# A change to a kernel

A Trainium2 kernel in Tile. Each change is traced through the code before it is run; then its result is given, and at the end why.

## The inputs

From the reference program:

~~~python
D_MODEL = 2048
BATCH = 1
SEQ = 512
DEPTH = 1
D_HGRN = D_MODEL // 2
HGRN_HEAD_DIM = 128
HGRN_HEADS = D_HGRN // HGRN_HEAD_DIM
D_CONV = D_MODEL - D_HGRN
D_MIX = D_HGRN + D_CONV
CONV_WIDTH = 3
CHUNK = 64
D_FF = -(-8 * D_MODEL // (3 * 256)) * 256
EPS = 1e-6
SPLIT_SIZES = (D_HGRN, D_HGRN, D_HGRN, D_HGRN, D_HGRN, D_CONV, D_CONV, D_CONV)
D_IN_PROJ = sum(SPLIT_SIZES)
SPLIT_OFFSETS = [int(o) for o in np.cumsum(SPLIT_SIZES)[:-1]]
kernel_name = "bidir_hgrn2_shortconv_hybrid"
_drawn_inputs = setup_inputs
def setup_inputs(seed: int = 0) -> dict:
    key = jax.random.key(seed)
    ks = jax.random.split(key, 12)
    f32 = jnp.float32
    nrm = lambda k, shape, fan_in: jax.random.normal(k, shape, f32) * (fan_in ** -0.5)
    return {
        "x": jax.random.normal(ks[0], (BATCH, SEQ, D_MODEL), f32),
        "attn_norm_w": 1.0 + 0.02 * jax.random.normal(ks[1], (DEPTH, D_MODEL), f32),
        "w_in": nrm(ks[2], (DEPTH, D_MODEL, D_IN_PROJ), D_MODEL),
        "lb_fwd": 0.1 * jax.random.normal(ks[3], (DEPTH, D_HGRN), f32),
        "lb_bwd": 0.1 * jax.random.normal(ks[4], (DEPTH, D_HGRN), f32),
        "hgrn_norm_w": 1.0 + 0.02 * jax.random.normal(ks[5], (DEPTH, D_HGRN), f32),
        "conv_w": nrm(ks[6], (DEPTH, CONV_WIDTH, D_CONV), CONV_WIDTH),
        "w_out": nrm(ks[7], (DEPTH, D_MIX, D_MODEL), D_MIX),
        "ffn_norm_w": 1.0 + 0.02 * jax.random.normal(ks[8], (DEPTH, D_MODEL), f32),
        "w_gate_up": nrm(ks[9], (DEPTH, D_MODEL, 2 * D_FF), D_MODEL),
        "w_down": nrm(ks[10], (DEPTH, D_FF, D_MODEL), D_FF),
        "final_norm_w": 1.0 + 0.02 * jax.random.normal(ks[11], (D_MODEL,), f32),
    }
def setup_inputs(seed=0):
    import zlib
    import numpy as np
    out = dict(_drawn_inputs(seed))
    spreads = {}
    factors = {'hgrn_norm_w': 7.588, 'ffn_norm_w': 4.744, 'final_norm_w': 2.903}
    for name, (base, spread) in spreads.items():
        noise = np.random.default_rng([zlib.crc32(name.encode()), seed]).standard_normal(out[name].shape)
        drawn = base * np.exp(spread * noise) if base else spread * noise
        out[name] = __import__('jax').numpy.asarray(drawn.astype(out[name].dtype))
    for name, factor in factors.items():
        out[name] = (out[name] * factor).astype(out[name].dtype)
    return out
~~~

## The kernel

This version passes the check below.

~~~python
import math
from contextlib import ExitStack
import concourse.bass as bass
import concourse.tile as tile
from concourse import mybir
F32 = mybir.dt.float32
F32R = mybir.dt.float32r
I32 = mybir.dt.int32
AF = mybir.ActivationFunctionType
ALU = mybir.AluOpType
PSUM = bass.MemoryType.PSUM
DRAM = bass.MemoryType.DRAM
P = 128
T = 512
DM = 2048
KT = DM // P
NH = 8
NCV = 8
DFF = 5632
FT = DFF // P
EPS = 1e-6
KBLOCKS = [16, 16, 12]
H = T // 2
QW = 8 * P
RAWB, HLB = 4, 5
SPN, TPN, HPN = 39, 8, 18
C_ATT, C_LBF, C_LBB, C_HN, C_CV, C_FFN, C_FIN = 0, 16, 24, 32, 40, 64, 80
NSM = 96
def vap(t, off, dims):
    a = t[:]
    return bass.AP(a.tensor, a.offset + off, [list(a.ap[0])] + [list(d) for d in dims])
class K:
    def __init__(self, ctx, tc):
        self.tc, self.nc, self.ctx = tc, tc.nc, ctx
        self.n = 0
        self.const = self.pool(ctx, "const", 1)
        self.wp = self.pool(ctx, "wp", 3)
        self.dp = self.pool(ctx, "dp", 1, DRAM)
    def pool(self, ctx, name, bufs, space=None, **kw):
        if space is not None:
            kw["space"] = space
        return ctx.enter_context(self.tc.tile_pool(name=name, bufs=bufs, **kw))
    def nm(self, s):
        self.n += 1
        return f"{s}_{self.n}"
    def slot(self, dt=F32, pool=None):
        return (pool or self.tp).tile([P, T], dt, tag="s", name=self.nm("s"))
    def bank(self, tag):
        return self.ps.tile([P, T], F32, tag=tag, name=self.nm(tag), bufs=self.banks[tag])
    def constants(self, small):
        nc = self.nc
        c = self.const
        self.mhalf = c.tile([P, 4], F32, name="mhalf")
        nc.vector.memset(self.mhalf, -0.5)
        warm = c.tile([P, 4], F32, name="warm")
        nc.scalar.activation(warm, self.mhalf, AF.Sigmoid)
        self.sm = c.tile([P, NSM], F32, name="sm")
        nc.scalar.dma_start(out=self.sm, in_=small)
        self.ones = c.tile([P, P], F32, name="ones")
        nc.gpsimd.memset(self.ones, 1.0)
        self.ident = c.tile([P, P], F32, name="ident")
        self.block_diag(self.ident, 1)
    def block_diag(self, e, B):
        nc = self.nc
        n = P // B
        nc.gpsimd.affine_select(e, self.ones, [[-B, n], [0, B]], ALU.is_ge, 0.0, 0, 1)
        nc.gpsimd.affine_select(e, e, [[B, n], [0, B]], ALU.is_ge, 0.0, B - 1, -1)
    def rec_constants(self, pool):
        nc = self.nc
        self.masks = []
        prev = self.ident
        for lb in range(7):
            if lb < 6:
                e = pool.tile([P, P], F32, tag="eq", name=f"eq{lb}", bufs=2)
                self.block_diag(e, 2 << lb)
            else:
                e = self.ones
            m = pool.tile([P, P], I32, name=f"mask{lb}")
            nc.vector.tensor_tensor(out=m, in0=e, in1=prev, op=ALU.subtract)
            self.masks.append(m)
            prev = e
        d = pool.tile([P, 16], F32, name="lb_d")
        lb = self.sm[:, C_LBF:C_LBF + 16]
        nc.vector.tensor_tensor(out=d, in0=lb, in1=lb, op=ALU.subtract)
        base = pool.tile([P, 16], F32, name="lb_base")
        nc.vector.memset(base, math.e)
        ex = pool.tile([P, 16], F32, name="lb_e")
        nc.gpsimd.tensor_tensor(out=ex, in0=base, in1=d, op=ALU.pow)
        rs = pool.tile([P, 16], F32, name="lb_r")
        nc.vector.reciprocal(out=rs, in_=ex)
        nc.vector.tensor_tensor(out=ex, in0=ex, in1=rs, op=ALU.mult)
        self.lb = pool.tile([P, 16], F32, name="lb")
        nc.vector.tensor_tensor(out=self.lb, in0=ex, in1=ex, op=ALU.subtract)
        self.omlb = pool.tile([P, 16], F32, name="omlb")
        nc.vector.tensor_scalar(out=self.omlb, in0=self.lb, scalar1=-1.0, scalar2=1.0,
                                op0=ALU.mult, op1=ALU.add)
    def sub(self, out, a, b):
        self.nc.vector.tensor_tensor(out=out, in0=a, in1=b, op=ALU.subtract)
    def add(self, out, a, b):
        self.nc.vector.tensor_tensor(out=out, in0=a, in1=b, op=ALU.add)
    def mul(self, out, a, b):
        self.nc.vector.tensor_tensor(out=out, in0=a, in1=b, op=ALU.mult)
    def split(self, hi, lo, src):
        self.nc.scalar.copy(hi, src)
        self.sub(lo, src, hi.bitcast(F32))
    def split_scaled(self, hi, lo, src, w):
        self.nc.scalar.activation(hi, src, AF.Copy, scale=w)
        self.nc.vector.scalar_tensor_tensor(out=lo, in0=src, scalar=w, in1=hi.bitcast(F32),
                                            op0=ALU.mult, op1=ALU.subtract)
    def hl(self, src, w=None, pool=None):
        pool = pool or self.sp
        hi, lo = self.slot(F32R, pool), self.slot(F32R, pool)
        if w is None:
            self.split(hi, lo, src)
        else:
            self.split_scaled(hi, lo, src, w)
        return hi, lo
    def load(self, dram, n=DM, pieces=1):
        raw = self.wp.tile([P, DM], F32, tag="raw", name=self.nm("raw"), bufs=RAWB)
        c = n // pieces
        for i in range(pieces):
            s = slice(i * c, (i + 1) * c)
            self.nc.sync.dma_start(out=raw[:, s], in_=dram[:, s])
        return raw
    def wsplit(self, src, n=QW, pieces=1):
        hi = self.wp.tile([P, QW], F32R, tag="hi", name=self.nm("hi"), bufs=HLB)
        lo = self.wp.tile([P, QW], F32R, tag="lo", name=self.nm("lo"), bufs=HLB)
        c = n // pieces
        for i in range(pieces):
            s = slice(i * c, (i + 1) * c)
            self.split(hi[:, s], lo[:, s], src[:, s])
        return hi, lo
    def weights(self, dram, n=DM, pieces=1):
        raw = self.load(dram, n, pieces)
        p = max(1, pieces * QW // n)
        return [self.wsplit(raw[:, c:min(c + QW, n)], min(QW, n - c), p) for c in range(0, n, QW)]
    def mm3(self, out, ahi, alo, bhi, blo, start, stop, **kw):
        mm = self.nc.tensor.matmul
        mm(out, ahi, bhi, start=start, stop=False, **kw)
        mm(out, ahi, blo, start=False, stop=False, **kw)
        mm(out, alo, bhi, start=False, stop=stop, **kw)
    def gemm(self, ws, act, t0=0, tn=T, tick=None):
        ps = self.bank("g")
        n = len(act)
        for k in range(n):
            hi, lo = ws[k // 8]
            s = slice((k % 8) * P, (k % 8 + 1) * P)
            ah, al = act[k]
            self.mm3(ps[:, :tn], hi[:, s], lo[:, s], ah[:, t0:t0 + tn], al[:, t0:t0 + tn],
                     k == 0, k == n - 1)
            if tick and k in (3, 7, 11, 15):
                tick()
        return ps
    def rstd(self, sq, n, tn=T):
        for r in self.rstd_steps(sq, n, tn):
            pass
        return r
    def rstd_steps(self, sq, n, tn=T, over=None):
        nc = self.nc
        g = tn // P
        ps = self.bank("m")
        for i in range(g):
            nc.tensor.matmul(ps[:, i:i + 1], sq[:, i * P:(i + 1) * P], self.ones[:, 0:1],
                             start=True, stop=True)
        ms = self.const.tile([P, 4], F32, tag="rs_ms", name=self.nm("ms"), bufs=2)
        nc.vector.tensor_scalar(out=ms[:, :g], in0=ps[:, :g], scalar1=1.0 / n, scalar2=EPS,
                                op0=ALU.mult, op1=ALU.add)
        rc = self.const.tile([P, 4], F32, tag="rs_rc", name=self.nm("rc"), bufs=2)
        nc.gpsimd.tensor_tensor(out=rc[:, :g], in0=ms[:, :g], in1=self.mhalf[:, :g], op=ALU.pow)
        if over is not None:
            nc.vector.reciprocal(out=ms[:, :g], in_=over[:, :g])
            self.mul(rc[:, :g], rc[:, :g], ms[:, :g])
        diag = self.slot()
        nc.vector.tensor_tensor(
            out=vap(diag, 0, [[P, g], [1, P]]), in0=vap(self.ident, 0, [[0, g], [1, P]]),
            in1=vap(rc, 0, [[1, g], [0, P]]), op=ALU.mult)
        yield
        pb = self.bank("m")
        nc.tensor.matmul(pb[:, :tn], self.ones, diag[:, :tn], start=True, stop=True)
        yield rc, pb
    def stationary(self, Kt, B):
        kc = self.slot()
        self.nc.scalar.copy(vap(kc, 0, [[2 * B, T // (2 * B)], [B, 2], [1, B]]),
                            vap(Kt, 0, [[2 * B, T // (2 * B)], [T + B, 2], [1, B]]))
        return kc
    def recurrence(self, q, Kt, T1, V, res):
        nc = self.nc
        rp = self.rp
        Qt = rp.tile([P, 2, T], F32, tag="Q", name=self.nm("Q"))
        self.mul(Qt[:, 0, :], q, T1[:, 1, :])
        self.mul(Qt[:, 1, :], q, T1[:, 0, :])
        A = rp.tile([P, 4, T], F32, tag="A", name=self.nm("A"))
        kd = self.slot()
        self.add(kd, Kt[:, 0, :], Kt[:, 1, :])
        self.mul(kd, kd, q)
        kc = self.stationary(Kt, 1)
        yield
        yield
        dc = self.bank("m")
        for g in range(4):
            nc.tensor.matmul(dc[:, g:g + 1], kd[:, g * P:(g + 1) * P], self.ones[:, 0:1],
                             start=True, stop=True)
        Ad = vap(A, 0, [[T + P, 4], [1, P]])
        self.mul(Ad, vap(self.ident, 0, [[0, 4], [1, P]]), vap(dc, 0, [[1, 4], [0, P]]))
        Tl, n = T1, T
        for lb in range(9):
            B = 1 << lb
            if B < P:
                ps = self.bank("r")
                for g in range(4):
                    dims = [[2 * B, P // (2 * B)], [T + B, 2], [1, B]]
                    nc.tensor.matmul(ps[:, g * P:(g + 1) * P], kc[:, g * P:(g + 1) * P],
                                     vap(Qt, g * P, dims), start=True, stop=True)
            elif B == P:
                ps = self.bank("r")
                for g in range(4):
                    d = g % 2
                    t = g ^ 1
                    nc.tensor.matmul(ps[:, g * P:(g + 1) * P], Kt[:, d, g * P:(g + 1) * P],
                                     Qt[:, 1 - d, t * P:(t + 1) * P], start=True, stop=True)
            else:
                for d in range(2):
                    ps = self.bank("r")
                    tq = 256 * (1 - d)
                    for j in range(2):
                        s = 2 * d + j
                        nc.tensor.matmul(ps[:, j * 256:(j + 1) * 256],
                                         Kt[:, d, s * P:(s + 1) * P],
                                         Qt[:, 1 - d, tq:tq + 256], start=True, stop=True)
                    nc.scalar.copy(A[:, 2 * d:2 * d + 2, tq:tq + 256],
                                   vap(ps, 0, [[256, 2], [1, 256]]))
                break
            np_ = T // (2 * B)
            kap = vap(Kt, 0, [[T + B, 2], [2 * B, np_], [1, B]])
            self.mul(kap, kap, vap(Tl, 1, [[n - 1, 2], [2, np_], [0, B]]))
            if 2 * B < P:
                kc = self.stationary(Kt, 2 * B)
            qb = vap(Qt, 0, [[2 * B, np_], [1, B]])
            self.mul(qb, qb, vap(Tl, n + 1, [[2, np_], [0, B]]))
            qf = vap(Qt, T + B, [[2 * B, np_], [1, B]])
            self.mul(qf, qf, vap(Tl, 0, [[2, np_], [0, B]]))
            if B < P:
                Tn = rp.tile([P, 2, n // 2], F32, tag=f"T{n // 2}", name=self.nm("T"))
                self.mul(Tn, vap(Tl, 0, [[n, 2], [2, n // 2]]), vap(Tl, 1, [[n, 2], [2, n // 2]]))
                Tl, n = Tn, n // 2
                nc.vector.copy_predicated(Ad, vap(self.masks[lb], 0, [[0, 4], [1, P]]),
                                          vap(ps, 0, [[P, 4], [1, P]]))
            else:
                nc.scalar.copy(vap(A, P, [[1280, 2], [384, 2], [1, P]]),
                               vap(ps, 0, [[256, 2], [128, 2], [1, P]]))
            yield
        yield "free"
        po = self.bank("r")
        for s in range(4):
            nc.tensor.matmul(po, V[s], A[:, s, :], start=(s == 0), stop=(s == 3))
        res.append(po)
def body(tc, xT, small, wi, wp, wo, wg, wd, out):
    with ExitStack() as ctx:
        k = K(ctx, tc)
        k.constants(small)
        k.sp = k.pool(ctx, "sp", SPN)
        k.tp = k.pool(ctx, "tp", TPN)
        k.ps = k.pool(ctx, "ps", 1, PSUM)
        k.banks = {"g": 4, "r": 3, "m": 1}
        x1d = k.dp.tile([KT, P, T], F32, name="x1d")
        fd = k.dp.tile([5, 8, P, T], F32, name="fd")
        md = k.dp.tile([KT, P, T], F32, name="md")
        hd = k.dp.tile([FT, P, T], F32, name="hd")
        with tc.manual_schedule(engines={mybir.EngineType.PE}):
            mhl, ssum = mixer(k, ctx, xT, wi, wp, md)
        forms, rho = out_proj(k, xT, mhl, ssum, wo, x1d, fd)
        E = mybir.EngineType
        with tc.manual_schedule(engines={E.PE, E.DVE, E.Activation}):
            gate_up(k, forms, fd, rho, wg, hd)
        down(k, hd, x1d, wd, out)
def mixer(k, ctx, xT, wi, wp, md):
    nc = k.nc
    rctx = ExitStack()
    k.rp = k.pool(rctx, "rp", 1)
    k.rec_constants(k.rp)
    sm = k.sm
    col = lambda i: sm[:, i:i + 1]
    hT = []
    raw = [k.wp.tile([P, DM], F32, tag="raw", name=k.nm("raw"), bufs=RAWB) for _ in range(2)]
    w0 = []
    for kt in range(KT):
        xs = k.slot()
        nc.sync.dma_start(out=xs, in_=xT[kt])
        if kt % 2 == 0:
            j = kt // 2
            s = slice((j % 4) * T, (j % 4 + 1) * T)
            nc.sync.dma_start(out=raw[j // 4][:, s], in_=wi[0, j // 4, :, s])
        hT.append(k.hl(xs, col(C_ATT + kt)))
        if kt % 2 == 0:
            if kt % 4 == 0:
                w0.append([k.wp.tile([P, QW], F32R, tag=t, name=k.nm(t), bufs=HLB) for t in ("hi", "lo")])
            d = slice((j % 2) * T, (j % 2 + 1) * T)
            k.split(w0[-1][0][:, d], w0[-1][1][:, d], raw[j // 4][:, s])
    pending = []
    free = []
    def tick():
        if pending:
            got = next(pending[0], "end")
            if got == "end":
                pending.pop(0)
            free.append(got)
    def values_mm(w, first):
        if first:
            pss = [k.bank(t) for t in "rrrg"]
            order = [(kt, t) for kt in range(KT) for t in range(4)]
        else:
            two = [k.bank("g") for _ in range(2)]
            pss = [two[t // 2] for t in range(4)]
            order = [(kt, t) for t in range(4) for kt in range(KT)]
        outs = [pss[t][:, o:o + 256] for t in range(4) for o in [0 if first else (t % 2) * 256]]
        for i, (kt, t) in enumerate(order):
            hi, lo = w[kt // 4]
            e = slice((kt % 4) * 256, (kt % 4 + 1) * 256)
            s = slice(t * P, (t + 1) * P)
            k.mm3(outs[t], hT[kt][0][:, s], hT[kt][1][:, s], hi[:, e], lo[:, e],
                  kt == 0, kt == KT - 1)
            if i % 8 == 7:
                tick()
        return outs
    def values(pss):
        vs = []
        for t in range(4):
            v = k.rp.tile([P, 256], F32, tag="v", name=k.nm("v"), bufs=8)
            nc.scalar.activation(v, pss[t], AF.Copy, scale=rk[:, t:t + 1])
            vs.append(v)
        return vs
    def proj_mm(i):
        return k.gemm(k.weights(wp[i]), hT, tick=tick)
    def evac(ps, pool=None):
        z = k.slot(pool=pool)
        k.mul(z, ps, R)
        return z
    def proj(i, pool=None):
        return evac(proj_mm(i), pool)
    psv = values_mm(w0, True)
    ps0 = [proj_mm(0)]
    ssum = k.slot(pool=k.sp)
    for kt in range(KT):
        xs = k.slot()
        nc.sync.dma_start(out=xs, in_=xT[kt])
        if kt == 0:
            nc.scalar.activation(ssum, xs, AF.Square)
        else:
            nc.scalar.activation(xs, xs, AF.Square)
            k.add(ssum, ssum, xs)
    ps0.append(proj_mm(1))
    rcol, rps = k.rstd(ssum, DM)
    R = k.slot(pool=k.sp)
    nc.scalar.copy(R, rps)
    rk = k.rp.tile([P, 4], F32, name="rk")
    nc.vector.tensor_copy(out=rk, in_=rcol)
    V = values(psv)
    mixed = {}
    mhl = []
    def again(i):
        if i in mixed:
            m = mixed[i]
        else:
            m = k.slot()
            nc.sync.dma_start(out=m, in_=md[i])
        return k.hl(m, pool=k.hp if i < 9 else None)
    def keep(i, m):
        sq = k.slot()
        nc.scalar.activation(sq, m, AF.Square)
        k.add(ssum, ssum, sq)
        if i >= KT - 2:
            mixed[i] = m
        else:
            nc.sync.dma_start(out=md[i], in_=m)
    def head_rest(h, q, Kt, T1, vs, get_gt):
        res = []
        yield from k.recurrence(q, Kt, T1, vs, res)
        o = k.slot()
        nc.scalar.copy(o, res[0])
        sq = k.slot()
        nc.scalar.activation(sq, o, AF.Square)
        yield
        for r in k.rstd_steps(sq, P):
            if r is None:
                yield
        k.mul(o, o, r[1])
        nc.vector.scalar_tensor_tensor(out=o, in0=o, scalar=col(C_HN + h), in1=get_gt[0],
                                       op0=ALU.mult, op1=ALU.mult)
        keep(h, o)
    for h in range(NH):
        hh = (h % 2) * P
        vs = [v[:, hh:hh + P] for v in V]
        q = evac(ps0[0], k.sp) if h == 0 else proj(4 * h, k.sp)
        s = k.slot()
        nc.scalar.activation(s, q, AF.Sigmoid)
        k.mul(q, q, s)
        z0 = evac(ps0[1]) if h == 0 else proj(4 * h + 1)
        if h:
            while "free" not in free:
                tick()
        free.clear()
        Kt = k.rp.tile([P, 2, T], F32, tag="K", name=k.nm("K"))
        T1 = k.rp.tile([P, 2, T], F32, tag="T512", name=k.nm("T1"))
        for d in range(2):
            z = z0 if d == 0 else proj(4 * h + 2)
            c = d * 8 + h
            nc.scalar.activation(T1[:, d, :], z, AF.Sigmoid)
            nc.scalar.activation(Kt[:, d, :], z, AF.Sigmoid, scale=-1.0)
            nc.vector.tensor_scalar(out=T1[:, d, :], in0=T1[:, d, :],
                                    scalar1=k.omlb[:, c:c + 1], scalar2=k.lb[:, c:c + 1],
                                    op0=ALU.mult, op1=ALU.add)
            nc.vector.tensor_scalar_mul(out=Kt[:, d, :], in0=Kt[:, d, :],
                                        scalar1=k.omlb[:, c:c + 1])
        gt = []
        pending.append(head_rest(h, q, Kt, T1, vs, gt))
        if len(pending) == 1:
            tick()
        g = proj(4 * h + 3, k.sp)
        s = k.slot()
        nc.scalar.activation(s, g, AF.Sigmoid)
        k.mul(g, g, s)
        gt.append(g)
        if h % 2 == 1 and h < NH - 1:
            w = [x for j in range(2) for x in k.weights(wi[(h + 1) // 2, j])]
            V = values(values_mm(w, False))
    for j in range(NCV):
        b = proj(32 + 3 * j)
        cg = proj(32 + 3 * j + 1)
        hc = proj(32 + 3 * j + 2)
        u = k.const.tile([P, T + 2], F32, tag="u", name=k.nm("u"), bufs=1)
        nc.vector.memset(u[:, 0:1], 0.0)
        nc.vector.memset(u[:, T + 1:T + 2], 0.0)
        k.mul(u[:, 1:T + 1], cg, hc)
        w = [col(C_CV + 3 * j + i) for i in range(3)]
        y = k.slot(pool=k.sp if 8 + j >= KT - 2 else None)
        nc.vector.tensor_scalar_mul(out=y, in0=u[:, 0:T], scalar1=w[0])
        for i in (1, 2):
            nc.vector.scalar_tensor_tensor(out=y, in0=u[:, i:T + i], scalar=w[i], in1=y,
                                           op0=ALU.mult, op1=ALU.add)
        k.mul(y, y, b)
        keep(8 + j, y)
        if j == 1:
            while pending:
                tick()
            rctx.close()
            k.hp = k.pool(ctx, "hp", HPN, reuse_waits="tile")
        if j >= 1:
            while len(mhl) < min(9, 2 * j):
                mhl.append(again(len(mhl)))
    while len(mhl) < KT:
        mhl.append(again(len(mhl)))
    return mhl, ssum
def out_proj(k, xT, mhl, ssum, wo, x1d, fd):
    nc = k.nc
    F = {}
    spilled = ["t4", "t1", "t2", "b22", "t3"]
    def form(name, j, src):
        f = k.slot(F32R, k.sp)
        k.split(f[:, :H], f[:, H:], src)
        if name in spilled:
            nc.sync.dma_start(out=fd[spilled.index(name), j], in_=f.bitcast(F32))
        else:
            F[name, j] = (f[:, :H], f[:, H:])
    steps = k.rstd_steps(ssum, DM)
    next(steps)
    X = {}
    total = None
    for i in range(KT):
        j = i // 2
        e = j + 8 * (i % 2)
        ws = k.weights(wo[e])
        xs = k.slot()
        nc.sync.dma_start(out=xs, in_=xT[e])
        ps = k.gemm(ws, mhl)
        x1 = k.slot()
        k.add(x1, ps, xs)
        nc.sync.dma_start(out=x1d[e], in_=x1)
        if i == 0:
            total = k.slot()
            nc.scalar.activation(total, x1, AF.Square)
            rc, pb = next(steps)
            S = k.slot(pool=k.sp)
            nc.scalar.copy(S, pb)
        else:
            nc.scalar.activation(xs, x1, AF.Square)
            k.add(total, total, xs)
        x = k.slot()
        nc.vector.scalar_tensor_tensor(out=x, in0=x1, scalar=k.sm[:, C_FFN + e:C_FFN + e + 1],
                                       in1=S, op0=ALU.mult, op1=ALU.mult)
        X[i % 2] = x
        if i % 2:
            b11, b12 = X[0][:, :H], X[0][:, H:]
            b21, b22 = X[1][:, :H], X[1][:, H:]
            form("b11", j, b11)
            form("b21", j, b21)
            form("b22", j, b22)
            k.sub(b11, b12, b11)
            form("t1", j, b11)
            k.sub(b12, b22, b12)
            form("t3", j, b12)
            k.sub(b22, b11, b22)
            form("t2", j, b22)
            k.add(b21, b21, b22)
            form("t4", j, b21)
    return F, k.rstd_steps(total, DM, over=rc)
def reload(k, F, fd):
    n = 0
    for i, name in enumerate(["t4", "t1", "t2", "b22", "t3"]):
        for j in range(8):
            f = k.slot(pool=k.hp if 8 <= n < 8 + HPN else k.sp)
            k.nc.sync.dma_start(out=f, in_=fd[i, j])
            F[name, j] = (f[:, :H].bitcast(F32R), f[:, H:].bitcast(F32R))
            n += 1
def product(k, ps, w, F, name, start, stop):
    for j in range(8):
        s = slice(j * P, (j + 1) * P)
        bh, bl = F[name, j]
        k.mm3(ps[:, :H], w[0][:, s], w[1][:, s], bh, bl, start and j == 0, stop and j == 7,
              skip_group_check=True)
class Pair:
    def __init__(self, k, f, wg, hd, lead):
        self.k, self.f, self.hd, self.lead = k, f, hd, lead
        r1, r2 = k.load(wg[f]), k.load(wg[FT + f])
        self.a11, self.a12, self.a21, self.a22 = r1[:, :QW], r1[:, QW:], r2[:, :QW], r2[:, QW:]
        if not lead:
            self.sop(5)
    def sop(self, p):
        k = self.k
        if p == 6:
            k.sub(self.a11, self.a11, self.a21)
            return
        out, in_ = {5: (self.a21, self.a22), 3: (self.a12, self.a11), 7: (self.a22, self.a11)}[p]
        if self.lead:
            k.add(out, out, in_)
        else:
            k.nc.gpsimd.dma_start(out=out, in_=in_, accum_op=ALU.add)
    def wsplit(self, p):
        if p == 5 and self.lead:
            self.sop(5)
        w = self.k.wsplit({2: self.a12, 3: self.a12, 4: self.a22, 5: self.a21, 7: self.a22}.get(p, self.a11))
        if p == 5:
            self.sop(6)
            self.sop(3)
            self.sop(7)
        return w
    def product(self, p, w, F):
        k = self.k
        if p == 1:
            self.g, self.v = k.slot(), k.slot()
            self.b, self.d = k.bank("g"), k.bank("g")
        elif p == 2:
            self.a = k.bank("r")
        elif p == 4:
            self.e = k.bank("r")
        bank, name, start, stop = {
            1: ("b", "b11", True, False), 2: ("a", "b21", True, True), 3: ("d", "b22", False, True),
            4: ("e", "t4", True, True), 5: ("d", "t1", True, False),
            6: ("b", "t2", False, False), 7: ("b", "t3", False, True)}[p]
        product(k, getattr(self, bank), w, F, name, start, stop)
    def post(self, p, rho):
        k, g, v = self.k, self.g, self.v
        copy = k.nc.scalar.copy
        if p == 1:
            copy(g[:, :H], self.b[:, :H])
        elif p == 2:
            k.add(g[:, :H], g[:, :H], self.a[:, :H])
        elif p == 5:
            copy(v[:, :H], self.d[:, :H])
        elif p == 6:
            copy(g[:, H:], self.b[:, :H])
        elif p == 3:
            k.add(g[:, H:], g[:, H:], self.d[:, :H])
            k.mul(g, g, rho)
            self.s = k.slot()
            k.nc.scalar.activation(self.s, g, AF.Sigmoid)
        elif p == 7:
            s = self.s
            copy(v[:, H:], self.b[:, :H])
            k.mul(g, g, rho)
            k.mul(g, g, s)
            k.add(s[:, H:], v[:, H:], v[:, :H])
            k.add(s[:, :H], v[:, H:], self.e[:, :H])
            k.mul(g, g, s)
            k.nc.sync.dma_start(out=self.hd[self.f], in_=g)
def gate_up(k, F, fd, rsteps, wg, hd):
    L = HLB - 1
    order = (1, 2, 4, 5, 6, 3, 7)
    steps = [(f, p) for f in (0, 1) for p in (1, 2)]
    steps += [(f, p) for p in order[2:] for f in (0, 1)]
    rest = []
    for f in range(2, FT):
        steps += [(f, 1), (f, 2)] + rest + [(f, 4), (f, 5), (f, 6)]
        rest = [(f, 3), (f, 7)]
    steps += rest
    pairs = {}
    ws = {}
    def pair(f):
        if f < FT and f not in pairs:
            pairs[f] = Pair(k, f, wg, hd, f < 2)
        return pairs.get(f)
    def wsplit(i):
        if i < len(steps):
            f, p = steps[i]
            ws[i] = pair(f).wsplit(p)
            if p == 6:
                pair(f + 1)
    pair(0)
    pair(1)
    reload(k, F, fd)
    for i in range(L):
        wsplit(i)
    next(rsteps)
    for i, (f, p) in enumerate(steps):
        if i:
            pairs[steps[i - 1][0]].post(steps[i - 1][1], rho)
        wsplit(i + L)
        pairs[f].product(p, ws.pop(i), F)
        if i == 1:
            _, pb = next(rsteps)
            rho = k.slot(pool=k.sp)
            k.nc.scalar.copy(rho, pb)
        if i == 0:
            rho = None
    pairs[steps[-1][0]].post(steps[-1][1], rho)
def down(k, hd, x1d, wd, out):
    nc = k.nc
    acc = []
    f0 = 0
    for nb in KBLOCKS:
        hid = []
        for i in range(nb):
            t = k.slot()
            nc.sync.dma_start(out=t, in_=hd[f0 + i])
            hid.append(k.hl(t, pool=k.hp if i < 9 else None))
        w = [wd[d, :, f0 * P:(f0 + nb) * P] for d in range(KT)]
        if f0 + nb == FT:
            for h in range(2):
                last(k, w, nb, hid, acc, out, h)
        else:
            for d in range(KT):
                if f0 == 0:
                    t = k.slot(pool=k.sp)
                    nc.sync.dma_start(out=t, in_=x1d[d])
                    acc.append(t)
                ps = k.gemm(k.weights(w[d], nb * P), hid)
                k.add(acc[d], acc[d], ps)
        f0 += nb
def last(k, w, nb, hid, acc, out, h):
    nc = k.nc
    ts = slice(h * H, (h + 1) * H)
    ssum = k.slot()[:, :H]
    for d in range(KT):
        ps = k.gemm(k.weights(w[d], nb * P), hid, h * H, H)
        a = acc[d][:, ts]
        k.add(a, a, ps[:, :H])
        if d == 0:
            nc.scalar.activation(ssum, a, AF.Square)
        else:
            sq = k.slot()[:, :H]
            nc.scalar.activation(sq, a, AF.Square)
            k.add(ssum, ssum, sq)
        nc.scalar.activation(a, a, AF.Copy, scale=k.sm[:, C_FIN + d:C_FIN + d + 1])
    _, pb = k.rstd(ssum, DM, H)
    for d in range(KT):
        a = acc[d][:, ts]
        k.mul(a, a, pb[:, :H])
        (nc.sync if d % 2 else nc.scalar).dma_start(out=out[d, :, ts], in_=a)
def layout(x, attn_norm_w, w_in, lb_fwd, lb_bwd, hgrn_norm_w, conv_w, w_out, ffn_norm_w,
           w_gate_up, w_down, final_norm_w):
    import numpy as np
    c = np.ascontiguousarray
    cols = lambda v: np.asarray(v).reshape(-1, P).T
    x, w_in, w_out = np.asarray(x), np.asarray(w_in)[0], np.asarray(w_out)[0]
    wgu, wdn = np.asarray(w_gate_up)[0], np.asarray(w_down)[0]
    conv = np.asarray(conv_w)[0].reshape(3, 8, P).transpose(2, 1, 0).reshape(P, 24)
    small = np.concatenate([cols(attn_norm_w), cols(lb_fwd), cols(lb_bwd), cols(hgrn_norm_w), conv,
                            cols(ffn_norm_w), cols(final_norm_w)], axis=1)
    win = w_in.reshape(KT, P, 64, P)
    order = []
    for h in range(NH):
        order += [h, 8 + h, 16 + h, 32 + h]
    for j in range(NCV):
        order += [40 + j, 48 + j, 56 + j]
    wp = win[:, :, order, :].transpose(2, 1, 0, 3).reshape(56, P, DM)
    wi = w_in[:, 3072:4096].reshape(2, 8, P, 4, 256).transpose(3, 0, 2, 1, 4).reshape(4, 2, P, DM)
    return {
        "xT": c(x[0].T).reshape(KT, P, T),
        "small": c(small),
        "wi": c(wi),
        "wp": c(wp),
        "wo": c(w_out.reshape(KT, P, KT, P).transpose(2, 1, 0, 3).reshape(KT, P, DM)),
        "wg": c(wgu.reshape(KT, P, 2 * FT, P).transpose(2, 1, 0, 3).reshape(2 * FT, P, DM)),
        "wd": c(wdn.reshape(FT, P, KT, P).transpose(2, 1, 0, 3).reshape(KT, P, DFF)),
    }
def kernel(**inputs):
    import numpy as np
    import concourse.bacc as _bacc
    from concourse.bass_utils import run_bass_kernel_spmd as _run
    arrays = layout(**inputs)
    nc = _bacc.Bacc("TRN2", target_bir_lowering=False, num_devices=1)
    args = [nc.dram_tensor(n, a.shape, mybir.dt.from_np(a.dtype), kind="ExternalInput").ap()
            for n, a in arrays.items()]
    args.append(nc.dram_tensor("outT", (KT, P, T), F32, kind="ExternalOutput").ap())
    with tile.TileContext(nc) as tc:
        body(tc, *args)
    r = _run(nc, [arrays], core_ids=[0])
    got = r.results[0]["outT"]
    return np.ascontiguousarray(got.reshape(DM, T).T).reshape(1, T, DM)
~~~

## The check

Each version is built for the chip and then run in the instruction-level simulator with its race detector on. The run must end, and the outputs must be finite and agree with the reference within bounds. A version can fail by a data race, a semaphore race, a deadlock, NaN or inf, wrong values, a read of memory that it has not written, or a refusal by the build. The simulator fills memory that was never written with NaN and refuses most reads of bytes that still belong to an earlier tile. Tile gives a tile its slot at its first write; tiles of one tag take their slots in the order in which the code first writes them, while other ready work may be reordered; a deadlock over slots is found when the kernel is built.

## Change 1, to the kernel above

~~~diff
--- before.py
+++ after.py
@@ -19,7 +19,6 @@
 DFF = 5632
 FT = DFF // P
 EPS = 1e-6
-KBLOCKS = [16, 16, 12]
 H = T // 2
 QW = 8 * P
 RAWB, HLB = 4, 5
@@ -265,13 +264,14 @@
         x1d = k.dp.tile([KT, P, T], F32, name="x1d")
         fd = k.dp.tile([5, 8, P, T], F32, name="fd")
         md = k.dp.tile([KT, P, T], F32, name="md")
-        hd = k.dp.tile([FT, P, T], F32, name="hd")
+        hd = k.dp.tile([FT - 32, P, T], F32, name="hd")
+        hfd = k.dp.tile([2, 8, 7, P, T], F32, name="hfd")
         with tc.manual_schedule(engines={mybir.EngineType.PE}):
             mhl, ssum = mixer(k, ctx, xT, wi, wp, md)
         forms, rho = out_proj(k, xT, mhl, ssum, wo, x1d, fd)
         E = mybir.EngineType
         with tc.manual_schedule(engines={E.PE, E.DVE, E.Activation}):
-            gate_up(k, forms, fd, rho, wg, hd)
+            ffn(k, forms, fd, rho, wg, wd, hd, hfd, x1d)
         down(k, hd, x1d, wd, out)
 def mixer(k, ctx, xT, wi, wp, md):
     nc = k.nc
@@ -503,47 +503,32 @@
             k.add(b21, b21, b22)
             form("t4", j, b21)
     return F, k.rstd_steps(total, DM, over=rc)
-def reload(k, F, fd):
-    n = 0
-    for i, name in enumerate(["t4", "t1", "t2", "b22", "t3"]):
-        for j in range(8):
-            f = k.slot(pool=k.hp if 8 <= n < 8 + HPN else k.sp)
-            k.nc.sync.dma_start(out=f, in_=fd[i, j])
-            F[name, j] = (f[:, :H].bitcast(F32R), f[:, H:].bitcast(F32R))
-            n += 1
-def product(k, ps, w, F, name, start, stop):
-    for j in range(8):
-        s = slice(j * P, (j + 1) * P)
-        bh, bl = F[name, j]
-        k.mm3(ps[:, :H], w[0][:, s], w[1][:, s], bh, bl, start and j == 0, stop and j == 7,
-              skip_group_check=True)
-class Pair:
-    def __init__(self, k, f, wg, hd, lead):
-        self.k, self.f, self.hd, self.lead = k, f, hd, lead
-        r1, r2 = k.load(wg[f]), k.load(wg[FT + f])
+ORDER = (1, 2, 4, 5, 6, 3, 7)
+FORMS = {1: "b11", 2: "b21", 4: "t4", 5: "t1", 6: "t2", 3: "b22", 7: "t3"}
+class Unit:
+    def __init__(self, k, rows, F, dma):
+        self.k, self.F, self.dma = k, F, dma
+        r1, r2 = [k.load(r) for r in rows]
         self.a11, self.a12, self.a21, self.a22 = r1[:, :QW], r1[:, QW:], r2[:, :QW], r2[:, QW:]
-        if not lead:
-            self.sop(5)
-    def sop(self, p):
+        if dma:
+            self.sum(self.a21, self.a22)
+    def sum(self, out, a):
+        if self.dma:
+            self.k.nc.gpsimd.dma_start(out=out, in_=a, accum_op=ALU.add)
+        else:
+            self.k.add(out, out, a)
+    def wsplit(self, p):
         k = self.k
-        if p == 6:
+        if p == 5 and not self.dma:
+            self.sum(self.a21, self.a22)
+        w = k.wsplit({1: self.a11, 2: self.a12, 4: self.a22, 5: self.a21, 6: self.a11,
+                      3: self.a12, 7: self.a22}[p])
+        if p == 5:
             k.sub(self.a11, self.a11, self.a21)
-            return
-        out, in_ = {5: (self.a21, self.a22), 3: (self.a12, self.a11), 7: (self.a22, self.a11)}[p]
-        if self.lead:
-            k.add(out, out, in_)
-        else:
-            k.nc.gpsimd.dma_start(out=out, in_=in_, accum_op=ALU.add)
-    def wsplit(self, p):
-        if p == 5 and self.lead:
-            self.sop(5)
-        w = self.k.wsplit({2: self.a12, 3: self.a12, 4: self.a22, 5: self.a21, 7: self.a22}.get(p, self.a11))
-        if p == 5:
-            self.sop(6)
-            self.sop(3)
-            self.sop(7)
+            self.sum(self.a12, self.a11)
+            self.sum(self.a22, self.a11)
         return w
-    def product(self, p, w, F):
+    def product(self, p, w):
         k = self.k
         if p == 1:
             self.g, self.v = k.slot(), k.slot()
@@ -552,12 +537,16 @@
             self.a = k.bank("r")
         elif p == 4:
             self.e = k.bank("r")
-        bank, name, start, stop = {
-            1: ("b", "b11", True, False), 2: ("a", "b21", True, True), 3: ("d", "b22", False, True),
-            4: ("e", "t4", True, True), 5: ("d", "t1", True, False),
-            6: ("b", "t2", False, False), 7: ("b", "t3", False, True)}[p]
-        product(k, getattr(self, bank), w, F, name, start, stop)
-    def post(self, p, rho):
+        bank, start, stop = {1: ("b", True, False), 2: ("a", True, True), 3: ("d", False, True),
+                             4: ("e", True, True), 5: ("d", True, False), 6: ("b", False, False),
+                             7: ("b", False, True)}[p]
+        ps = getattr(self, bank)
+        for j in range(8):
+            s = slice(j * P, (j + 1) * P)
+            bh, bl = self.F[FORMS[p], j]
+            k.mm3(ps[:, :H], w[0][:, s], w[1][:, s], bh, bl, start and j == 0, stop and j == 7,
+                  skip_group_check=True)
+    def post(self, p):
         k, g, v = self.k, self.g, self.v
         copy = k.nc.scalar.copy
         if p == 1:
@@ -570,81 +559,151 @@
             copy(g[:, H:], self.b[:, :H])
         elif p == 3:
             k.add(g[:, H:], g[:, H:], self.d[:, :H])
+            self.s = k.slot()
+        elif p == 7:
+            copy(v[:, H:], self.b[:, :H])
+    def lower(self):
+        k, s, v = self.k, self.s, self.v
+        k.add(s[:, H:], v[:, H:], v[:, :H])
+        k.add(s[:, :H], v[:, H:], self.e[:, :H])
+        return s
+class GateUp(Unit):
+    def post(self, p, rho, done):
+        super().post(p)
+        k, g = self.k, self.g
+        if p == 3:
             k.mul(g, g, rho)
-            self.s = k.slot()
             k.nc.scalar.activation(self.s, g, AF.Sigmoid)
         elif p == 7:
-            s = self.s
-            copy(v[:, H:], self.b[:, :H])
             k.mul(g, g, rho)
-            k.mul(g, g, s)
-            k.add(s[:, H:], v[:, H:], v[:, :H])
-            k.add(s[:, :H], v[:, H:], self.e[:, :H])
-            k.mul(g, g, s)
-            k.nc.sync.dma_start(out=self.hd[self.f], in_=g)
-def gate_up(k, F, fd, rsteps, wg, hd):
+            k.mul(g, g, self.s)
+            k.mul(g, g, self.lower())
+            done(g)
+class Down(Unit):
+    def post(self, p, add0, add1):
+        super().post(p)
+        if p == 7:
+            for out, t in ((add0, self.g), (add1, self.lower())):
+                self.k.nc.gpsimd.dma_start(out=out, in_=t, accum_op=ALU.add)
+def ffn(k, F, fd, rsteps, wg, wd, hd, hfd, x1d):
+    nc = k.nc
     L = HLB - 1
-    order = (1, 2, 4, 5, 6, 3, 7)
-    steps = [(f, p) for f in (0, 1) for p in (1, 2)]
-    steps += [(f, p) for p in order[2:] for f in (0, 1)]
+    order = [16 * b + j + 8 * i for b in range(2) for j in range(8) for i in range(2)]
+    order += range(32, FT)
+    later = []
+    first = []
+    rho = []
+    def form(b, name, j, src, a=None, sign=None):
+        if a is not None:
+            (k.add if sign else k.sub)(src, a[0], a[1])
+        f = k.slot(F32R)
+        k.split(f[:, :H], f[:, H:], src)
+        nc.sync.dma_start(out=hfd[b, j, list(FORMS.values()).index(name)], in_=f.bitcast(F32))
+    def done(n):
+        def put(g):
+            f = order[n]
+            if n >= 32:
+                nc.sync.dma_start(out=hd[f - 32], in_=g)
+            elif n % 2 == 0:
+                first.append(g)
+            else:
+                g0 = first.pop()
+                b, j = n // 16, f % 8
+                b11, b12, b21, b22 = g0[:, :H], g0[:, H:], g[:, :H], g[:, H:]
+                later.extend([
+                    lambda: form(b, "b11", j, b11),
+                    lambda: form(b, "b21", j, b21),
+                    lambda: form(b, "b22", j, b22),
+                    lambda: form(b, "t1", j, b11, (b12, b11)),
+                    lambda: form(b, "t3", j, b12, (b22, b12)),
+                    lambda: form(b, "t2", j, b22, (b11, b22)),
+                    lambda: form(b, "t4", j, b21, (b21, b22), True)])
+        return put
+    F = [F, {}, {}]
+    make = []
+    for n in range(FT):
+        f = order[n]
+        make.append((lambda f=f, n=n: GateUp(k, (wg[f], wg[FT + f]), F[0], n > 1),
+                     lambda u, p, n=n: u.post(p, rho[0] if rho else None, done(n))))
+    for b in range(2):
+        c = slice(b * DM, (b + 1) * DM)
+        for d in range(8):
+            make.append((lambda b=b, c=c, d=d: Down(k, (wd[d, :, c], wd[d + 8, :, c]), F[1 + b], False),
+                         lambda u, p, d=d: u.post(p, x1d[d], x1d[d + 8])))
+    ends = [FT - 1, FT + 7]
+    zipped = [0] + [x for e in ends for x in (e - 1, e + 1)]
+    steps = []
     rest = []
-    for f in range(2, FT):
-        steps += [(f, 1), (f, 2)] + rest + [(f, 4), (f, 5), (f, 6)]
-        rest = [(f, 3), (f, 7)]
+    n = 0
+    while n < len(make):
+        group = [n, n + 1] if n in zipped else [n]
+        s = [(m, p) for p in ORDER for m in group]
+        if len(group) == 1:
+            steps += s[:2] + rest + s[2:5]
+            rest = s[5:]
+        else:
+            steps += rest + s
+            rest = []
+        n += len(group)
     steps += rest
-    pairs = {}
+    units = {}
     ws = {}
-    def pair(f):
-        if f < FT and f not in pairs:
-            pairs[f] = Pair(k, f, wg, hd, f < 2)
-        return pairs.get(f)
+    def unit(n):
+        if n < len(make):
+            units[n] = make[n][0]()
     def wsplit(i):
         if i < len(steps):
-            f, p = steps[i]
-            ws[i] = pair(f).wsplit(p)
-            if p == 6:
-                pair(f + 1)
-    pair(0)
-    pair(1)
-    reload(k, F, fd)
+            n, p = steps[i]
+            ws[i] = units[n].wsplit(p)
+            if p == 7:
+                unit(n + 2)
+    def reload(phase, p):
+        for j in range(8):
+            f = k.slot(pool=k.hp if p in (4, 5) else k.sp)
+            i = list(FORMS).index(p)
+            nc.sync.dma_start(out=f, in_=fd[i - 2, j] if phase == 0 else hfd[phase - 1, j, i])
+            F[phase][FORMS[p], j] = (f[:, :H].bitcast(F32R), f[:, H:].bitcast(F32R))
+    def post(i):
+        n, p = steps[i]
+        make[n][1](units[n], p)
+    unit(0)
+    unit(1)
+    for p in ORDER[2:]:
+        reload(0, p)
     for i in range(L):
         wsplit(i)
-    next(rsteps)
-    for i, (f, p) in enumerate(steps):
+    for i, (n, p) in enumerate(steps):
         if i:
-            pairs[steps[i - 1][0]].post(steps[i - 1][1], rho)
+            post(i - 1)
+        if later:
+            later.pop(0)()
         wsplit(i + L)
-        pairs[f].product(p, ws.pop(i), F)
-        if i == 1:
+        units[n].product(p, ws.pop(i))
+        if i == 2:
+            next(rsteps)
+        if i == 5:
             _, pb = next(rsteps)
-            rho = k.slot(pool=k.sp)
-            k.nc.scalar.copy(rho, pb)
-        if i == 0:
-            rho = None
-    pairs[steps[-1][0]].post(steps[-1][1], rho)
+            rho.append(k.slot(pool=k.sp))
+            nc.scalar.copy(rho[0], pb)
+        if n in ends:
+            reload(ends.index(n) + 1, p)
+    post(len(steps) - 1)
 def down(k, hd, x1d, wd, out):
     nc = k.nc
     acc = []
-    f0 = 0
-    for nb in KBLOCKS:
-        hid = []
-        for i in range(nb):
-            t = k.slot()
-            nc.sync.dma_start(out=t, in_=hd[f0 + i])
-            hid.append(k.hl(t, pool=k.hp if i < 9 else None))
-        w = [wd[d, :, f0 * P:(f0 + nb) * P] for d in range(KT)]
-        if f0 + nb == FT:
-            for h in range(2):
-                last(k, w, nb, hid, acc, out, h)
-        else:
-            for d in range(KT):
-                if f0 == 0:
-                    t = k.slot(pool=k.sp)
-                    nc.sync.dma_start(out=t, in_=x1d[d])
-                    acc.append(t)
-                ps = k.gemm(k.weights(w[d], nb * P), hid)
-                k.add(acc[d], acc[d], ps)
-        f0 += nb
+    f0, nb = 32, FT - 32
+    hid = []
+    for i in range(nb):
+        t = k.slot()
+        nc.sync.dma_start(out=t, in_=hd[i])
+        hid.append(k.hl(t, pool=k.hp if i < 9 else None))
+    w = [wd[d, :, f0 * P:(f0 + nb) * P] for d in range(KT)]
+    for d in range(KT):
+        t = k.slot(pool=k.sp)
+        nc.sync.dma_start(out=t, in_=x1d[d])
+        acc.append(t)
+    for h in range(2):
+        last(k, w, nb, hid, acc, out, h)
 def last(k, w, nb, hid, acc, out, h):
     nc = k.nc
     ts = slice(h * H, (h + 1) * H)
~~~

### Trace

1. The diff in order.
   - `KBLOCKS` goes. `SPN, TPN, HPN = 39, 8, 18` stays.
   - `hd` shrinks to 12 tiles, and a DRAM tile `hfd` [2, 8, 7, P, T] is added. `ffn` replaces `gate_up` inside the manual PE/DVE/Activation schedule.
   - The module-level `reload` and `product` go. `ORDER` and `FORMS` are added.
   - `Pair` becomes `Unit`, with the same raw quarters, `g` and `r` banks, and DMA accumulates.
   - `GateUp` and `Down` supply `post`. `Down` accumulates into `x1d` by a gpsimd DMA.
   - `ffn` holds 60 units, a new order, new forms of hidden tiles, a nested `reload`, and a later rho.
   - `down` keeps only the last 12 hidden tiles and reads `x1d` into `acc`.

2. Step list. `ends` is [43, 51] and `zipped` is [0, 42, 44, 50, 52]. The groups are (0,1), singles 2 to 41, (42,43), (44,45), singles 46 to 49, (50,51), (52,53), singles 54 to 59, which gives 60 units. The first steps are (0,1),(1,1),(0,2),(1,2),(0,4),(1,4),(0,5) and so on up to (0,7),(1,7). Then come (2,1),(2,2),(2,4),(2,5),(2,6),(3,1),(3,2),(2,3),(2,7). Before group 42 the tail is (41,3),(41,7),(42,1),(43,1).

3. Is a unit built before its first split? `if p == 7: unit(n + 2)` builds unit 2 at the split of (0,7), before (2,1). The split of (40,7) builds 42 and that of (41,7) builds 43, ahead of (43,1). Each unit takes two of the four `raw` slots, and the split for p=7 is unit n's last raw read, so two units fit. Those lines close the question.

4. Raw arithmetic. After the split of p=5, `k.sub(self.a11, self.a11, self.a21)` runs, then the sums into a12 and a22. Splits 1, 2 and 4 have already read their unsummed quarters. With `dma` set, a21 is summed at construction, and only p=5 and the subtraction read it. The values match the old `sop` sequence.

5. PSUM. A zipped group holds b and d for two units, four `g` banks. On `r`, a0 and a1 are read by post(2) before the e banks of p=4 are first written. At (0,4) three banks hold a0, a1, e0; (1,4) takes a0's bank, whose read was emitted after (0,2). Group 44 starts after post(42,7), and (45,1) follows (44,1), whose product is preceded by post(43,7). The banks of b42 and d42 have their last reads in post(42,7) and post(42,3), emitted before (44,1). The ring holds.

6. Form indexing. `list(FORMS.values())` is b11, b21, t4, t1, t2, b22, t3. `list(FORMS).index(p)` gives the same positions. `fd[i - 2, j]` yields t4=0, t1=1, t2=2, b22=3, t3=4, which is the order of `spilled`. The lambdas take t1=b12-b11, t3=b22-b12, t2=t1-b22, t4=b21+t2, as `out_proj` does. `order` pairs f=16b+j with 16b+j+8, matching the weight halves of `wd[d, :, c]`. The indices agree.

7. Slots of pool `sp` during phase 0. Which tiles must be live together? In `out_proj`, `f = k.slot(F32R, k.sp)` and `F[name, j] = ...` keep b11 and b21: 2 × 8 = 16 `sp` slots. `for p in ORDER[2:]: reload(0, p)` runs p = 4, 5, 6, 3, 7, with `pool=k.hp if p in (4, 5) else k.sp`. So t4 and t1 take 16 of the 18 `hp` slots, while t2, b22 and t3 take 3 × 8 = 24 `sp` slots. The sum is 16 + 24 = 40, and `rho.append(k.slot(pool=k.sp))` makes 41.

8. That disagrees with 39, so it is set against the old code. There `8 <= n < 8 + HPN` put 18 of the 40 reloads in `hp` and 22 in `sp`: 16 + 22 + 1 = 39, exactly the pool. The new choice leaves two `hp` slots unused and asks for two more in `sp`. No hunk raises `SPN`.

9. Could one of the 40 be released in time? The b11 and b21 forms are read in `product` by every unit from 0 to 43, through `F[0]`; their last readers are (43,1) and (43,2). The reloaded t2, b22 and t3 are likewise read through unit 43. Freed `mhl`, `S` and `ssum` slots are already part of the 39 and supply no more. The 40th tile is t3 with j=7, written by `nc.sync.dma_start(out=f, in_=fd[i - 2, j])`.

10. Following that tile: its first write needs a slot. The earliest release comes after PE finishes (43,1). PE is under `manual_schedule`, so its code order stands, and (0,7) comes far before (43,1). The product of (0,7) at j=7 reads `F["t3", 7]`, the very tile that has no slot. The write waits on (43,1), (43,1) sits behind (0,7), and (0,7) waits on the write. Rho would be next in the same tag and cannot be placed either, though post(0,3) needs it. The cycle involves no timing.

11. Remaining places, briefly. rho: `next(rsteps)` at i=2 and the copy at i=5; the first `post` that uses it is for (0,3), step 8, so the name is filled first. `Down.post` evaluates `self.lower()` before either DMA and writes SBUF to DRAM from gpsimd, the queue that the Trainium skill requires for accumulating DMAs. Its skill page on DMA also warns that an accumulate beside another access to the same bytes needs a wait on the earlier one; the accesses of `x1d[d]` are all on one Tile DRAM tile, whose dependencies Tile tracks. In `down`, `sp` holds 16 `acc` tiles and no hidden splits, as 12 tiles put 9 in `hp` and 3 × 2 = 6 in `sp`; 22 fit.

12. Weighing. Indices, banks and arithmetic hold. The slot demand of `sp` exceeds its 39 slots on every schedule, at the reload of t3 for phase 0, before any output exists. The forecast is a slot deadlock found when the kernel is built, as `sp` needs 40 tiles live at once and then 41 with rho.

Verdict before the run: it deadlocks (chance of passing: 4 in 100).

### Result

The version deadlocked.

~~~text
DeadlockException: Deadlock detected!
Tile raw_1223_7874 (needed by I-7875, InstDMACopy from kernel.py::122) is waiting for a slot of tag 'raw' of pool 'wp' (bufs=4); all of that tag's slots are held by raw_1135_7499, raw_1136_7501, raw_1137_7503, raw_1138_7505.
Tile s_1178_7585 (needed by I-7586, InstDMACopy from kernel.py::664) is waiting for a slot of tag 's' of pool 'sp' (bufs=39); all of that tag's slots are held by s_1003_6637, s_1004_6640, s_1028_6803, s_1029_6806, s_1053_6969, s_1054_6972, s_1078_7135, s_1079_7138, s_1103_7301, s_1104_7304, s_1128_7467, s_1129_7470, s_1155_7539, s_1156_7541, s_1157_7543, s_1158_7545, s_1159_7547, s_1160_7549, s_1161_7551, s_1162_7553, s_1163_7555, s_1164_7557, s_1165_7559, s_1166_7561, s_1167_7563, s_1168_7565, s_1169_7567, s_1170_7569, s_1171_7571, s_1172_7573, s_1173_7575, s_1174_7577, s_1175_7579, s_1176_75 [cut]
If the tiles on a line above must be live at the same time, raise bufs= for their tag or give some of them another tag.
  line 763, in kernel: with tile.TileContext(nc) as tc:
~~~

## Trying a fix

Steps 7 to 10 found this. The waiting s_1178 in sp is the reload of t3, j=7; PE needs it at (0,7), while bufs=39 are all held. The raw_1223 line is unit 2's load, held up behind it. Two reloads must move into the two idle hp slots.

~~~diff
--- before.py
+++ after.py
@@ -660,5 +660,5 @@
     def reload(phase, p):
         for j in range(8):
-            f = k.slot(pool=k.hp if p in (4, 5) else k.sp)
+            f = k.slot(pool=k.hp if p in (4, 5) or (p == 7 and j > 5) else k.sp)
             i = list(FORMS).index(p)
             nc.sync.dma_start(out=f, in_=fd[i - 2, j] if phase == 0 else hfd[phase - 1, j, i])
~~~

sp now holds 16 kept forms, 22 reloads and rho, exactly 39; hp holds 18. The choice depends on p and j alone, so in later phases each form tile comes from the pool in which its predecessor frees a slot after units 43 and 51. Neither pool has a spare slot. What the deadlock may have hidden is a fault in the accumulates into x1d, in the hidden forms in tp, or a larger error from the new products; the recount shows none. Chance of passing: 85 in 100.

The patched version passed the check.

The run confirms that moving two reloads is enough for the check; the patched version was not run on a chip. It cures the fault by placement, adds no ordering and keeps the whole change, giving up only the two idle `hp` slots. Raising `SPN` was another place, its space untried. "Neither pool has a spare slot" is false for the later phases: `rho` ends with the post of (43,7), which leaves one slot of `sp` free.

## Why change 1 failed

Tiles of one tag that must be live together need a slot each; the build's own message states that rule. Before the change, `8 <= n < 8 + HPN` protected these lines: it filled all 18 `hp` slots by count and left `sp` exactly what it could hold. Choosing the pool by product number dropped that count.

On a chip. The build stops while the instructions are being ordered, so no program exists and nothing reaches a chip.

The trace in hindsight. The forecast before the first run was right, and for the real cause; steps 7 to 10 decided it.

Two side claims are false. Step 11 says "the first `post` that uses it is for (0,3), step 8"; counted from zero as in `ffn`, (0,3) is index 10 and index 8 is (0,6). Step 11 also says "no hidden splits" in `sp`, though its own sum, 6, is right: three hidden tiles, two splits each.

The first result settled the slot count only. The patched version keeps the order of units, the form indices, the `x1d` accumulates and `TPN` = 8, and passes, so the deadlock hid no second fault that the check finds.

To carry over. When a change regroups which pool each long-lived tile comes from, add up per pool the tiles that are live together, kept ones and later ones of the same tag included, and compare with `bufs`, even if the total over all pools is unchanged.
